# A change to a kernel

A Trainium2 kernel in raw Bass. Each change is traced through the code before it is run; then its result is given, and at the end why.

## The inputs

From the reference program:

~~~python
D_MODEL = 2048
BATCH = 1
SEQ = 256
DEPTH = 2
HEAD_DIM = 128
N_HEADS = D_MODEL // HEAD_DIM
N_SB_HEADS = N_HEADS // 2
N_FOX_HEADS = N_HEADS - N_SB_HEADS
Q_BLOCK = 128
POOL_WINDOWS = (2, 4, 8, 16)
N_POOL_GROUPS = len(POOL_WINDOWS)
POOL_GROUP = D_MODEL // N_POOL_GROUPS
D_FF = ((int(8 * D_MODEL / 3) + 255) // 256) * 256
CONV_WIDTH = 3
N_MOD = 6
EPS = 1e-6
N_ATTN_LAYERS = (DEPTH + 1) // 2
N_POOL_LAYERS = DEPTH // 2
kernel_name = "stickbreak_fox_pool_convffn_adaln"
_drawn_inputs = setup_inputs
def setup_inputs(seed: int = 0) -> dict:
    key = jax.random.key(seed)
    ks = jax.random.split(key, 16)
    n = jax.random.normal
    D, F2 = D_MODEL, 2 * D_FF
    return {
        "x": n(ks[0], (BATCH, SEQ, D), jnp.float32),
        "c": n(ks[1], (BATCH, D), jnp.float32),
        "w_mod": n(ks[2], (DEPTH, D, N_MOD * D), jnp.float32) * (0.5 * D ** -0.5),
        "b_mod": n(ks[3], (DEPTH, N_MOD * D), jnp.float32) * 0.02,
        "norm_gain": 1.0 + 0.1 * n(ks[4], (DEPTH, 2, D), jnp.float32),
        "w_attn_in": n(ks[5], (N_ATTN_LAYERS, D, 3 * D + N_FOX_HEADS), jnp.float32) * D ** -0.5,
        "b_forget": jax.random.uniform(ks[6], (N_ATTN_LAYERS, N_FOX_HEADS), jnp.float32, 1.0, 4.0),
        "w_attn_out": n(ks[7], (N_ATTN_LAYERS, D, D), jnp.float32) * D ** -0.5,
        "w_pool": n(ks[8], (N_POOL_LAYERS, N_POOL_GROUPS, POOL_GROUP, POOL_GROUP), jnp.float32) * POOL_GROUP ** -0.5,
        "pool_scale": 1.0 + 0.1 * n(ks[9], (N_POOL_LAYERS, D), jnp.float32),
        "w_up": n(ks[10], (DEPTH, D, F2), jnp.float32) * D ** -0.5,
        "conv_w": n(ks[11], (DEPTH, CONV_WIDTH, F2), jnp.float32) * CONV_WIDTH ** -0.5,
        "conv_b": n(ks[12], (DEPTH, F2), jnp.float32) * 0.02,
        "w_down": n(ks[13], (DEPTH, D_FF, D), jnp.float32) * D_FF ** -0.5,
        "final_gain": 1.0 + 0.1 * n(ks[14], (D,), jnp.float32),
    }
def setup_inputs(seed=0):
    import zlib
    import numpy as np
    out = dict(_drawn_inputs(seed))
    spreads = {}
    factors = {'conv_b': 7.199}
    for name, (base, spread) in spreads.items():
        noise = np.random.default_rng([zlib.crc32(name.encode()), seed]).standard_normal(out[name].shape)
        drawn = base * np.exp(spread * noise) if base else spread * noise
        out[name] = __import__('jax').numpy.asarray(drawn.astype(out[name].dtype))
    for name, factor in factors.items():
        out[name] = (out[name] * factor).astype(out[name].dtype)
    return out
~~~

## The kernel

This version passes the check below. Parts that the changes do not touch are left out, as marked.

~~~python
from contextlib import ExitStack
import concourse.bass as bass
from concourse import mybir
ALU = mybir.AluOpType
ACT = mybir.ActivationFunctionType
F32 = mybir.dt.float32
F32R = mybir.dt.float32r
AX_X = mybir.AxisListType.X
P = 128
NEG = -1.0e30
EPS = 1e-6
ds = bass.ds
def decoder_trunk(nc, x, c, w_mod, b_mod, norm_gain, w_attn_in, b_forget, w_attn_out, w_pool,
                  pool_scale, w_up, conv_w, conv_b, w_down, final_gain, out):
    _, SEQ, D = x.shape
# ... lines 16 to 18 left out
    NF = b_forget.shape[1]
    HD = 128
    QT = SEQ // P
    KT = D // P
    FT = FF // P
    FT2 = 2 * FT
    assert SEQ == 256 and D == 2048 and LAYERS == 2 and NF == 8 and FT == 44
    SCALE = float(HD) ** -0.5
    NH = D // HD
    NSB = NH - NF
    UNIT_K, UNIT_N = 4, 512
    Q_QKV, Q_OUT, Q_UP, Q_DOWN = 12, 4, 2 * FT // 4, FT // 4
    QUAD_OUT = Q_QKV
    QUAD_FFN = [Q_QKV + Q_OUT, Q_QKV + Q_OUT + Q_UP + Q_DOWN + 1]
# ... lines 33 to 38 stand in the diff
    G_POOL = G_FFN[1] - 4
    CHUNKS = w_mod.shape[2] // 512
    SH1, SC1, G1, SH2, SC2, G2 = [16 * n for n in range(6)]
    with ExitStack() as ctx:
        def sb(name, shape, dt=F32):
            return ctx.enter_context(nc.sbuf_tensor(name, shape, dt))
        def sem(name):
            return ctx.enter_context(nc.semaphore(name))
        x_tok = sb("x_tok", [P, QT, D])
        h_hi = sb("h_hi", [P, KT, SEQ], F32R)
        h_lo = sb("h_lo", [P, KT, SEQ], F32R)
        g_hi = sb("g_hi", [P, 16, SEQ], F32R)
        g_lo = sb("g_lo", [P, 16, SEQ], F32R)
        raw = sb("raw", [P, 4, UNIT_K * UNIT_N])
        w_hi = sb("w_hi", [P, 4, 2, UNIT_N], F32R)
        w_lo = sb("w_lo", [P, 4, 2, UNIT_N], F32R)
        mraw = sb("mraw", [P, 4, 2, 512])
        macc = sb("macc", [P, 2, 2, 512])
        prm = sb("prm", [P, 11 * P])
        mods = sb("mods", [P, LAYERS * 96])
        amul = sb("amul", [P, 2 * LAYERS, KT])
        gps = sb("gps", [P, KT])
        cond = sb("cond", [P, KT])
        ssq = sb("ssq", [P, 2 * LAYERS + 1, QT, 4])
        nrm = sb("nrm", [P, 2 * LAYERS + 1, 4, QT])
        scrap = sb("scrap", [P, 1])
        ident = sb("ident", [P, P])
        ones = sb("ones", [P, P])
        negones = sb("negones", [P, P])
        negtri = sb("negtri", [P, P])
        tri = sb("tri", [P, P])
        keep = sb("keep", [P, 384])
        drop = sb("drop", [P, 384])
        dropf = sb("dropf", [P, 384])
# ... lines 73 to 80 stand in the diff
        Fq = sb("Fq", [P, NF, QT])
        fst = sb("fst", [P, 5, NF, QT])
        ps = ctx.enter_context(nc.psum_tensor("ps", [P, 8, 512], F32))
        xnT = work[:, 0:4096].rearrange("p (k t) -> p k t", k=KT)
        xn_first = raw[:, 2:4, :]
# ... lines 86 to 88 left out
        vv = work[:, 2048:3072].rearrange("p (a n) -> p a n", a=QT)
# ... lines 90 to 92 left out
        zs = work[:, 0:2048].rearrange("p (b a n) -> p b a n", b=2, a=QT)
        xn = work[:, 0:2048].rearrange("p (s a n) -> p s a n", s=2, a=QT)
        tmpn = work[:, 2048:3072].rearrange("p (t n) -> p t n", t=4)
        junk = work[:, 2048:3072].rearrange("p (a n) -> p a n", a=QT)
        gated = work[:, 3072:4096].rearrange("p (a n) -> p a n", a=QT)
# ... lines 98 to 120 left out
        def bank_tile(g2, t):
            return ps[:, 2 * g2 + t // 2, (t % 2) * 256:(t % 2) * 256 + 256]
# ... lines 123 to 129 left out
        s_x = sem("x_landed")
        s_wf = sem("wf_landed")
        raw_landed = [sem(f"raw_landed{n}") for n in range(4)]
# ... lines 133 to 137 left out
        prm_ready = sem("prm_ready")
        x_t = sem("x_transposed")
        x_copied = sem("x_copied")
        cond_s = sem("cond_silu")
        hi_ready = sem("hi_ready")
        lo_ready = sem("lo_ready")
        sub_used = sem("sub_used")
# ... lines 145 to 147 left out
        mod_acc = sem("mod_acc")
# ... lines 149 to 158 left out
        gate_fill = sem("gate_fill")
        gate_ready = sem("gate_ready")
        ms_ready = sem("ms_ready")
        rt_ready = sem("rt_ready")
# ... lines 163 to 170 stand in the diff
        z_done = sem("z_done")
        sb_act = sem("sb_act")
        l_ready = sem("l_ready")
        sp_ready = sem("sp_ready")
# ... lines 175 to 196 left out
        for hg in range(4):
# ... lines 198 to 211 left out
        for pos in sorted(SCHED):
# ... lines 213 to 222 left out
        def qkv_unit(pos):
            hg, j = divmod(pos, 12)
            return (hg, "kqv"[j % 3], j // 3) if hg == 0 else (hg, "kqv"[j // 4], j % 4)
        def qkv_slot(g):
            return 2 if g == 2 else g % 2
# ... lines 228 to 233 left out
        def first_chunk(s):
            return 4 * (s % 2) + s // 2
# ... lines 236 to 241 left out
        for pos in range(POS0, 64):
            for ch, j in mod_at(pos):
                if j == 7:
                    MOD_SUM[next(at for at in (pos + 2, pos + 1, *range(pos + 3, 64)) if at not in MOD_SUM and
                                 not any(k == "o" and n not in (13, 15) for k, n in SCHED.get(at, [])))] = ch
# ... lines 247 to 253 left out
        C_POOL = C_MASKS + sum(1 + (2 << gr) - 1 + 4 + 2 for gr in range(4))
        block = ctx.enter_context(nc.Block())
        @block.sync
        def _(sp):
# ... lines 258 to 263 stand in the diff
                         norm_gain.rearrange("l a (r p) -> (l a r) p", p=P)).then_inc(s_prm, 16)
            for l in range(LAYERS):
                sp.dma_start(prow[0:96, (1 + l) * P:(2 + l) * P], rows(b_mod[l])).then_inc(s_prm, 16)
# ... lines 267 to 286 stand in the diff
            for n, (cg, ks) in enumerate(OUT_UNITS):
                load(QUAD_OUT + n // 4, n % 4,
                     w_attn_out[0, 512 * ks:512 * ks + 512, 512 * cg:512 * cg + 512])
            for l in range(LAYERS):
# ... lines 291 to 294 left out
                for g0, n in BLOCKS:
                    with sp.Fori(0, n) as i:
                        for half in range(2):
                            for ks in range(4):
                                load(q + 2 * i + half, ks,
                                     w_up[l, 512 * ks:512 * ks + 512, ds(half * FF + 512 * g0 + 512 * i, 512)])
                    q += 2 * n
                    if n == 4:
                        with sp.Fori(0, 4) as i:
# ... lines 304 to 313 left out
            for b in range(8):
                k0, a = 4 * (b // 2), b % 2
                sp.wait_ge(y_ready, b + 1)
                sp.dma_start(out[0, a * P:(a + 1) * P, k0 * P:(k0 + 4) * P],
                             o_tok[:, a, k0 * P:(k0 + 4) * P]).then_inc(s_out, 16)
            sp.wait_ge(s_out, 16 * 8)
        @block.gpsimd
        def _(pool):
# ... lines 322 to 332 left out
            def early_piece(c_all, c_l, j):
# ... lines 334 to 338 left out
                else:
                    pool.wait_ge(mod_acc, 14 * c_all + 2 * j - 14)
                land(0, c_l, j, mod_slot(2, j), extra_landed[j - 5] if j >= 5 else mod_landed[j])
            def piece(l, c_all, c_l, j):
                if j < 4:
                    if not (isinstance(c_all, int) and c_all == 0):
                        pool.wait_ge(mod_acc, 14 * c_all + 2 * j - 6)
                elif j == 4:
                    pool.wait_ge(mod_first, 2 * c_all + 2)
                else:
                    pool.wait_ge(mod_acc, 14 * c_all + 2 * j - 8)
# ... lines 350 to 382 left out
            for gr in range(4):
# ... lines 384 to 391 left out
                for c0 in (0, 256):
                    pool.wait_ge(consts, steps[0])
                    const(pool.tensor_tensor(pmat[:, gr, c0:c0 + P], pmat[:, gr, c0:c0 + P], ident[:, :],
                                             ALU.subtract))
            assert steps[0] == C_POOL
            pieces(1, 0, CHUNKS)
        @block.tensor
# ... lines 399 to 405 stand in the diff
                        o = bank_tile(g2, t)
                        wh, wl = (w[:, s, kk, t * P:(t + 1) * P] for w in (w_hi, w_lo))
                        ah, al = act_hi[:, k + kk, :], act_lo[:, k + kk, :]
                        st = first and kk == 0 and t % 2 == 0
                        mm(o, wh, ah, start=st, stop=False, skip_group_check=True)
                        mm(o, wh, al, start=False, stop=False, skip_group_check=True)
                        i = mm(o, wl, ah, start=False, stop=last_half and kk == 1, skip_group_check=True)
                i.then_inc(sub_used, 1)
            def unit(q, j, k0, first, last, act_hi, act_lo, g2, h_need=None):
                for h in range(2):
                    if h_need is not None:
                        pe.wait_ge(hlo_ready, h_need + k0 + 2 * h + 2)
                    sub(q, j, h, k0 + 2 * h, last and h == 1, first and h == 0, act_hi, act_lo, g2)
            def unit_tok(q, j, k0, first, last, act_hi, act_lo, g2, h_need=None):
# ... lines 420 to 426 stand in the diff
                        for a in range(QT):
                            o = ps[:, 2 * g2 + a, :]
                            ah, al = (w[:, k, a * P:(a + 1) * P] for w in (act_hi, act_lo))
                            st = first and h == 0 and kk == 0
                            sp_ = last and h == 1 and kk == 1
                            mm(o, ah, w_hi[:, s, kk, :], start=st, stop=False)
# ... lines 433 to 438 stand in the diff
            def mod_sum(c_all, a, o_written):
                pe.wait_ge(mod_added, c_all + 1)
                if not (isinstance(c_all, int) and c_all == 0):
                    pe.wait_ge(mod_ready, c_all)
                if o_written:
                    pe.wait_ge(o_lo, o_written)
                for t in range(4):
                    i = mm(ps[:, 7, 256 + t:257 + t], macc[:, a, 0, t * P:(t + 1) * P], ones[:, 0:1],
                           start=True, stop=True)
                i.then_inc(mod_red, 1)
            def gate_rows(nth, col):
                for cg, bank in enumerate(GATE_BANKS[nth]):
                    if bank in GATE_BANKS[nth][:cg]:
                        pe.wait_ge(gate_ready, 4 * nth + 1)
                    for t in range(4):
                        i = mm(ps[:, bank, t * P:(t + 1) * P], col(4 * cg + t).to_broadcast([P, P]), ident[:, :],
                               start=True, stop=True)
                    i.then_inc(gate_fill, 1)
            def transposes(n):
                for c in range(4):
                    pe.wait_ge(xn_dve, 4 * n + c - 3)
                    pe.wait_ge(xn_act, 4 * n + c - 3)
                    for p in range(2):
# ... lines 462 to 472 left out
                        i.then_inc(x_t, 1)
            pe.wait_ge(consts, C_IDENT)
            pe.wait_ge(s_c, 16)
            nc.tensor.transpose(ps[:, 7, 0:KT], prow[0:KT, 0:P], ident[0:KT, 0:KT]).then_inc(c_t, 1)
# ... lines 477 to 483 left out
            for b in range(8):
                if b >= 4:
                    pe.wait_ge(x_copied, b - 3)
# ... lines 487 to 491 left out
                i.then_inc(x_t, 1)
            pe.wait_ge(prm_ready, 3)
# ... lines 494 to 515 left out
            def suffix_sums(n):
# ... lines 517 to 521 left out
                mm(z[:, 256:384], negtri[:, :], spn[:, 256:384], start=False, stop=True,
                   skip_group_check=True).then_inc(cum_done, 1)
# ... lines 524 to 531 left out
            def head_out(n, mods_written):
# ... lines 533 to 539 left out
                elif n:
                    pe.wait_ge(o_lo, n)
                pe.wait_ge(mod_ready, mods_written)
                pe.wait_ge(bank1_free, 3 * (n // 4) + 3)
                w = weights_buf(n)
                v0, v1 = (vv[:, a, (n % 4) * HD:(n % 4 + 1) * HD] for a in range(QT))
                mm(out_bank(n), v0, w[:, 0:256], start=True, stop=False)
# ... lines 547 to 562 stand in the diff
                pe.wait_ge(f_dve, 2)
                mm(ps[:, 6, 0:NF], tri[:, :], nls[:, 0, :], start=True, stop=True)
                mm(ps[:, 6, NF:2 * NF], ones[:, :], nls[:, 0, :], start=True, stop=False)
                mm(ps[:, 6, NF:2 * NF], tri[:, :], nls[:, 1, :], start=False, stop=True).then_inc(f_done, 1)
            def attention_steps(pos):
# ... lines 568 to 571 left out
                for kind, n in SCHED.get(pos, []):
                    if kind == "z":
                        scores(n)
                    elif kind == "c":
                        (suffix_sums if n < NSB else flip_probs)(n)
                    else:
                        head_out(n, MODS[pos])
                if mod_sum_at(pos) is not None:
                    ch = mod_sum_at(pos)
                    mod_sum(ch, (ch + 1) % 2, o_before(pos))
# ... lines 582 to 606 stand in the diff
                pos = 48 + n
                if n == 6:
                    pe.wait_ge(mod_ready, 12)
                    pe.wait_ge(att_free, len(ALLOC))
# ... lines 611 to 613 left out
                if ks == 0:
                    group_slot_free(G_OUT + cg)
                pe.wait_ge(o_lo, 4 * (ks + 1))
                unit_tok(QUAD_OUT + n // 4, n % 4, 4 * ks, ks == 0, ks == 3, g_hi, g_lo, cg % 2)
# ... lines 618 to 622 left out
            def mlp(l):
# ... lines 624 to 626 left out
                for g0, n in BLOCKS:
                    last_block = n == 3
                    with_mod = l == 0 or g0 == 0
                    with pe.Fori(0, n) as i:
                        for half in range(2):
                            group_slot_free(g + 2 * i + half)
                            pe.wait_ge(t_ready, KT * nm + 4 * half + 4)
                            for ks in range(4):
                                unit(q + 2 * i + half, ks, 4 * ks, ks == 0, ks == 3, h_hi, h_lo, half,
                                     h_need=KT * nm)
                        if with_mod:
                            pe.wait_ge(t_ready, KT * nm + KT)
# ... lines 639 to 646 left out
                    if not last_block:
                        with pe.Fori(0, 2) as i:
                            for half in range(2):
                                group_slot_free(g + 2 * i + half)
                                for ks in range(4):
                                    if l == 0 and half == 1 and ks == 0:
                                        mod_sum(2 * i + ch, 1, NH)
                                    pe.wait_ge(glo_ready, 2 * (gi + g0 + ks + 1))
# ... lines 655 to 661 left out
                    else:
                        for cg in range(4):
                            group_slot_free(g + cg)
                            for ks in range(3):
# ... lines 666 to 668 left out
                                pe.wait_ge(glo_ready, 2 * (gi + g0 + ks + 1))
# ... lines 670 to 672 left out
            pe.wait_ge(t_ready, 2 * KT)
# ... lines 674 to 677 left out
            def pool_project(gr):
                group_slot_free(G_POOL + gr)
                if gr < 2:
                    pe.wait_ge(t_ready, 2 * KT + 4 * gr + 4)
                unit_tok(QUAD_POOL, gr, 4 * gr, True, True, h_hi, h_lo, gr % 2, h_need=2 * KT)
            def pool_tokens(gr):
                pe.wait_ge(bank0_free, G_POOL + gr + 1)
                pe.wait_ge(bank1_free, G_POOL + gr + 1)
                pe.wait_ge(t_ready, 3 * KT)
# ... lines 687 to 691 left out
                mm(pool_bank(gr, 1), pmat[:, gr, 2 * P:3 * P], z1, start=False, stop=True).then_inc(pool_y, 1)
# ... lines 693 to 706 left out
        @block.scalar
        def _(act):
            def A(o, i, f, **kw):
                return nc.scalar.activation(o, i, f, **kw)
# ... lines 711 to 717 stand in the diff
                      ACT.Copy).then_inc(hi_ready, 1)
            def first_products(c_all, a, red):
                act.wait_ge(*mod_landing(c_all, 0))
                if red is not None:
                    act.wait_ge(mod_red, red)
                for kk in range(2):
                    A(macc[:, a, kk, :], mraw[:, 0, kk, :], ACT.Copy,
                      scale=cond[:, kk:kk + 1]).then_inc(mod_first, 1)
            def squares(n, cg):
                for a in range(QT):
                    if n == 0:
                        act.wait_ge(s_x, 16)
                    else:
                        act.wait_ge(x_done, XD[n] + 2 * cg + a + 1)
                        act.wait_ge(sq_ready, 8 * n + 2 * cg + a - 1)
                    A(raw[:, 2 + a, 512 * cg:512 * cg + 512] if n == 0 else junk[:, a, :],
                      x_tok[:, a, 512 * cg:512 * cg + 512], ACT.Square,
                      accum_out=ssq[:, n, a, cg:cg + 1]).then_inc(sq_ready, 1)
            def root(n):
                act.wait_ge(ms_ready, n + 1)
                A(nrm[:, n, 2, :], nrm[:, n, 1, :], ACT.Sqrt).then_inc(rt_ready, 1)
            def sqrt_table():
                A(scrap[:, :], ones[:, 0:1], ACT.Sqrt)
            def gate_copy(nth, cg):
                row = grow_out if nth == 0 else grow_mlp
                act.wait_ge(gate_fill, 4 * nth + cg + 1)
                A(row[:, 512 * cg:512 * cg + 512], ps[:, GATE_BANKS[nth][cg], :], ACT.Copy).then_inc(gate_ready, 1)
            def normalized(n):
                act.wait_ge(rn_ready, n + 1)
                for c in range(4):
                    if c >= 2:
                        act.wait_ge(x_t, 8 * n + 2 * c - 2)
                    A(xn[:, c % 2, 1, :], x_tok[:, 1, 512 * c:512 * c + 512], ACT.Copy,
                      scale=nrm[:, n, 3, 1:2]).then_inc(xn_act, 1)
            def modulate(n, tiles=range(KT)):
                for t in tiles:
                    act.wait_ge(t_ready, n * KT + t + 1)
                    A(h_hi[:, t, :], tmpn[:, t % 4, :] if n else xnT[:, t, :], ACT.Copy).then_inc(hhi_ready, 1)
            act.wait_ge(c_t, 1)
# ... lines 757 to 762 stand in the diff
                    i = A(prm[:, k * P:k * P + ROWS[k]], ps[:, 4 + b, (k - n0) * P:(k - n0) * P + ROWS[k]],
# ... lines 764 to 786 stand in the diff
                if n >= 2:
                    act.wait_ge(sp_ready, n - 1)
                A(L, z, ACT.Abs).then_inc(sb_act, 1)
                act.wait_ge(sb_act, 2 * n + 1)
                A(L, L, ACT.Exp, scale=-1.0).then_inc(sb_act, 1)
                act.wait_ge(sb_act, 2 * n + 2)
                A(L, L, ACT.Ln, bias=1.0).then_inc(l_ready, 1)
            def softmax_exp(n):
                f = n - NSB
                act.wait_ge(bias_ready, f + 1)
                for a, (lo, hi) in enumerate(((0, P), (P, 384))):
                    A(att[:, f % 4, lo:hi], att[:, f % 4, lo:hi], ACT.Exp, bias=fst[:, 2, f, a:a + 1],
# ... lines 799 to 806 left out
            def stick_weights(n):
                act.wait_ge(att_free, ALLOC[("z", n)] + 1)
                A(weights_buf(n), weights_buf(n), ACT.Exp).then_inc(w_ready, 1)
            def head_hi(n):
                act.wait_ge(o_done, n + 1)
                A(g_hi[:, n, :], out_bank(n), ACT.Copy).then_inc(o_hi, 1)
            def attention_steps(pos):
                if pos == 11:
                    act.wait_ge(f_dve, 1)
                    A(fg[:, 1], fg[:, 0], ACT.Abs).then_inc(f_act, 1)
                    act.wait_ge(f_act, 1)
                    A(fg[:, 2], fg[:, 1], ACT.Exp, scale=-1.0).then_inc(f_act, 1)
                    act.wait_ge(f_act, 2)
                    A(fg[:, 3], fg[:, 2], ACT.Ln, bias=1.0).then_inc(f_act, 1)
                for kind, n in SCHED.get(pos, []):
                    if kind == "z":
                        (softplus_tail if n < NSB else softmax_exp)(n)
                    elif kind == "c" and n < NSB:
                        stick_weights(n)
                    elif kind == "o":
                        head_hi(n)
                for kind, n in SCHED.get(pos, []):
                    if kind == "z" and n >= NSB:
                        softmax_scale(n)
            for pos in range(POS0, 64):
                attention_steps(pos)
                if pos == 54:
                    for cg in range(4):
                        gate_copy(0, cg)
                    act.wait_ge(consts, C_ONES)
                    sqrt_table()
# ... lines 838 to 850 stand in the diff
                        else:
                            act.wait_ge(z_done, 4 * hg)
                    for b, bank_free in enumerate((bank0_free, bank1_free)):
                        A(dst[:, 512 * b:512 * b + 512], ps[:, 2 * qkv_slot(g) + b, :], ACT.Copy,
                          scale=SCALE if kind == "q" else 1.0).then_inc(bank_free, 1)
                n = pos - 48
                if n in (6, 7, 11):
                    squares(1, {6: 0, 7: 1, 11: 2}[n])
            split(16, 1)
            def boundary(n, gates):
# ... lines 861 to 863 left out
                squares(n, 3)
# ... lines 865 to 871 left out
            def conv_last_tap(l, used, dst, first_tile, slot, need):
                act.wait_ge(sub_used, used)
                act.wait_ge(gg_ready, need)
                for t in range(4):
                    A(dst[:, t, :], bank_tile(slot, t), ACT.Identity,
                      scale=prm[:, ds(first_tile + CWcol(l, 2) + t, 1)],
                      bias=prm[:, ds(first_tile + CBcol(l) + t, 1)]).then_inc(conv_act, 1)
            def mlp(l):
                q, g, gi = QUAD_FFN[l], G_FFN[l], 11 * l
                ch = 24 if l == 0 else 44
                for g0, n in BLOCKS:
                    with_mod = l == 0 or g0 == 0
                    with act.Fori(0, n) as i:
# ... lines 885 to 894 left out
                        for b in range(2):
                            act.wait_ge((bank0_free, bank1_free)[b], g + 2 * i + 2)
                            A(yg[:, 2 * b:2 * b + 2, :], yg[:, 2 * b:2 * b + 2, :], ACT.Silu).then_inc(silu_done, 1)
                        for b in range(2):
                            act.wait_ge(gg_ready, 2 * i + (2 * (gi + g0) + b + 2))
                            A(g_hi[:, ds(4 * i + 2 * b, 2), :], yg[:, 2 * b:2 * b + 2, :],
                              ACT.Copy).then_inc(ghi_ready, 1)
# ... lines 902 to 933 left out
            for u in range(4):
                split(QUAD_POOL + (u + 2) // 4, (u + 2) % 4)
                act.wait_ge(sub_used, 8 * QUAD_POOL + 2 * u + 2)
                if u >= 2:
                    act.wait_ge(pool_y, u - 1)
                A(zs[:, u % 2, 0, :], ps[:, 2 * (u % 2), :], ACT.Copy).then_inc(bank0_free, 1)
            for cg in range(3):
                squares(3, cg)
            boundary(3, None)
            mlp(1)
            squares(4, 3)
            root(4)
        @block.vector
        def _(dve):
            V = nc.vector
            steps = [0]
            def step(ins):
                ins.then_inc(dve_step, 1)
                steps[0] += 1
# ... lines 953 to 960 stand in the diff
                                    raw[:, j % 4, h * 1024:(h + 1) * 1024].rearrange("p (k n) -> p k n", k=2),
                                    w_hi[:, s, :, :].bitcast(F32), ALU.subtract).then_inc(lo_ready, 1)
            def piece(c_all, j, a):
                if j:
                    dve.wait_ge(*mod_landing(c_all, j))
                    for kk in range(2):
                        k = 2 * j + kk
                        if j == 1:
                            dve.wait_ge(mod_first, 2 * c_all + kk + 1)
                        else:
                            dve.wait_ge(mod_acc, 14 * c_all + k - 3)
                        V.scalar_tensor_tensor(macc[:, a, kk, :], mod_slot(c_all, j)[:, kk, :], cond[:, k:k + 1],
                                               macc[:, a, kk, :], ALU.mult, ALU.add).then_inc(mod_acc, 1)
                if j == 7:
                    dve.wait_ge(mod_acc, 14 * c_all + 14)
                    V.tensor_tensor(macc[:, a, 0, :], macc[:, a, 0, :], macc[:, a, 1, :],
                                    ALU.add).then_inc(mod_added, 1)
            def mod_bias(c_all, l, c_l):
                dve.wait_ge(mod_red, c_all + 1)
                V.tensor_tensor(mods[:, ds(4 * c_l + 96 * l, 4)], ps[:, 7, 256:260],
                                prm[:, ds(P * (1 + l) + 4 * c_l, 4)], ALU.add).then_inc(mod_ready, 1)
            def norm_stats(n):
                dve.wait_ge(sq_ready, 8 * n + 8)
                step(V.reduce_sum(nrm[:, n, 0, :], ssq[:, n, :, :], AX_X))
                V.tensor_scalar(nrm[:, n, 1, :], nrm[:, n, 0, :], 1.0 / D, EPS, ALU.mult, ALU.add).then_inc(ms_ready, 1)
            def norm_rstd(n):
                dve.wait_ge(rt_ready, n + 1)
                V.reciprocal(nrm[:, n, 3, :], nrm[:, n, 2, :]).then_inc(rn_ready, 1)
                dve.wait_ge(rn_ready, n + 1)
            def norm_gain_vec(n, k0=0, k1=KT):
                l, m = n // 2, n % 2
                dve.wait_ge(mod_ready, k1 // 2 if n == 0 else 24 * l + (20 if m else 8))
                sc = 96 * l + (SC2 if m else SC1)
                step(V.tensor_scalar(amul[:, n, k0:k1], mods[:, sc + k0:sc + k1], 1.0, None, ALU.add))
                step(V.tensor_tensor(amul[:, n, k0:k1], amul[:, n, k0:k1],
                                     prm[:, GAIN + KT * n + k0:GAIN + KT * n + k1], ALU.mult))
            def normalized(n):
                for c in range(4):
                    if c >= 2:
                        dve.wait_ge(x_t, 8 * n + 2 * c - 2)
# ... lines 1001 to 1004 left out
            def scaled(n, t):
                if n == 0:
                    dve.wait_ge(x_copied, t // 2 + 1)
                    src, dst = xnT[:, t, :], xnT[:, t, :]
                else:
                    dve.wait_ge(x_t, 8 * n + t // 2 + 1)
                    src, dst = ps[:, t // 2, (t % 2) * 256:(t % 2) * 256 + 256], tmpn[:, t % 4, :]
                    if t >= 4:
                        dve.wait_ge(hhi_ready, n * KT + t - 3)
                        dve.wait_ge(hlo_ready, n * KT + t - 3)
                V.tensor_scalar(dst, src, amul[:, n, t:t + 1], mods[:, shift_at(n) + t:shift_at(n) + t + 1],
                                ALU.mult, ALU.add).then_inc(t_ready, 1)
            def h_rest(n, t):
                dve.wait_ge(t_ready, n * KT + t + 1)
                dve.wait_ge(hhi_ready, n * KT + t + 1)
                V.tensor_tensor(h_lo[:, t, :], tmpn[:, t % 4, :] if n else xnT[:, t, :],
                                h_hi[:, t, :].bitcast(F32), ALU.subtract).then_inc(hlo_ready, 1)
            def modulate(n, k0=0):
                for t in range(k0, KT + 2):
                    if t < KT:
                        scaled(n, t)
                    if t >= k0 + 2:
                        h_rest(n, t - 2)
            def residual(g, used, slot, row, col, gates, before):
                dve.wait_ge(sub_used, used)
# ... lines 1030 to 1032 left out
                for a in range(QT):
                    V.tensor_tensor(gated[:, a, :], ps[:, 2 * slot + a, :], row[:, ds(col, 512)],
                                    ALU.mult).then_inc((bank0_free, bank1_free)[a], 1)
                for a in range(QT):
# ... lines 1037 to 1080 stand in the diff
                if n >= 2:
                    dve.wait_ge(cum_done, n - 1)
                step(V.scalar_tensor_tensor(spn, att_bank(("z", n)), 0.0, att[:, n % 2, :], ALU.max, ALU.add))
                V.tensor_tensor(spn, spn, keep[:, :], ALU.mult).then_inc(sp_ready, 1)
            def stick_exponent(n):
# ... lines 1086 to 1088 left out
                V.scalar_tensor_tensor(weights_buf(n), att_bank(("z", n)), 0.0, drop[:, :],
                                       ALU.min, ALU.add).then_inc(att_free, 1)
            def softmax_bias(n):
# ... lines 1092 to 1098 left out
                V.tensor_tensor(pb, att_bank(("z", n)), dropf[:, :], ALU.add).then_inc(att_free, 1)
# ... lines 1100 to 1103 left out
                V.tensor_tensor(fst[:, 2, f, :], Fq[:, f, :], fst[:, 1, f, :],
                                ALU.subtract).then_inc(bias_ready, 1)
            def softmax_rsum(n):
                f = n - NSB
                dve.wait_ge(p_exp, 2 * f + 2)
                V.reciprocal(fst[:, 4, f, :], fst[:, 3, f, :]).then_inc(rsum_ready, 1)
            def take_flipped(n):
                dve.wait_ge(cum_done, n + 1)
                dve.wait_ge(o_done, max(n - 3, NSB))
                V.tensor_copy(weights_buf(n), att_bank(("c", n))).then_inc(att_free, 1)
            def head_lo(n):
                dve.wait_ge(o_hi, n + 1)
                V.tensor_tensor(g_lo[:, n, :], out_bank(n), g_hi[:, n, :].bitcast(F32),
                                ALU.subtract).then_inc(o_lo, 1)
            def attention_steps(pos):
                if pos == 10:
                    dve.wait_ge(f_done, 1)
                    dve.wait_ge(s_wf, 32)
# ... lines 1122 to 1138 left out
                for kind, n in todo:
                    if kind == "z" and n < NSB:
                        stick_softplus(n)
                    elif kind == "z":
                        softmax_bias(n)
                for kind, n in todo:
                    if kind == "c" and n >= NSB:
                        take_flipped(n)
                for kind, n in todo:
                    if kind == "z" and n >= NSB:
                        softmax_rsum(n)
                    elif kind == "o":
                        head_lo(n)
            dve.wait_ge(consts, C_MASKS)
            for pos in range(POS0, 64):
                if pos == 14:
                    dve.wait_ge(f_dve, 3)
                attention_steps(pos)
                if mod_sum_at(pos) is not None:
# ... lines 1158 to 1164 stand in the diff
                    norm_gain_vec(1)
                if n in (6, 7, 11, 15):
                    cg = {6: 0, 7: 1, 11: 2, 15: 3}[n]
                    residual(G_OUT + cg, 2 * (pos + 1), cg % 2, grow_out, 512 * cg, cg + 1, 2 * cg if cg else None)
            split(16, 1)
            def conv_taps(l, dst, first_tile, slot, c0):
                for b in range(2):
                    dve.wait_ge(conv_act, c0 + 2 * b + 2)
                    for tap, sh in ((1, 1), (0, 2)):
                        for t in (2 * b, 2 * b + 1):
                            if tap == 0:
                                dve.wait_ge(conv_tap, c0 + t + 1)
                            i = V.scalar_tensor_tensor(
                                dst[:, t, sh:SEQ], bank_tile(slot, t)[:, 0:SEQ - sh],
# ... lines 1179 to 1183 left out
            def mlp(l):
# ... lines 1185 to 1187 left out
                for g0, n in BLOCKS:
                    with_mod = l == 0 or g0 == 0
                    last_block = n == 3
                    with dve.Fori(0, n) as i:
# ... lines 1192 to 1207 left out
                        for b in range(2):
                            dve.wait_ge(ghi_ready, 2 * i + (2 * (gi + g0) + b + 1))
                            V.tensor_tensor(g_lo[:, ds(4 * i + 2 * b, 2), :], yg[:, 2 * b:2 * b + 2, :],
                                            g_hi[:, ds(4 * i + 2 * b, 2), :].bitcast(F32),
                                            ALU.subtract).then_inc(glo_ready, 1)
# ... lines 1213 to 1280 left out
            for u in range(4):
                split(QUAD_POOL + (u + 2) // 4, (u + 2) % 4)
                dve.wait_ge(sub_used, 8 * QUAD_POOL + 2 * u + 2)
                if u >= 2:
                    dve.wait_ge(pool_y, u - 1)
                V.tensor_copy(zs[:, u % 2, 1, :], ps[:, 2 * (u % 2) + 1, :]).then_inc(bank1_free, 1)
# ... lines 1287 to 1293 left out
            for b in range(8):
# ... lines 1295 to 1297 left out
                V.scalar_tensor_tensor(o_tok[:, a, 512 * cg:512 * cg + 512], x_tok[:, a, 512 * cg:512 * cg + 512],
                                       nrm[:, 4, 3, a:a + 1], ps[:, 4 + cg, :], ALU.mult, ALU.mult).then_inc(y_ready, 1)
# ... lines 1300 to 1317 left out
~~~

## The check

Each version is built for the chip and then run in the instruction-level simulator with its race detector on. The run must end, and the outputs must be finite and agree with the reference within bounds. A version can fail by a data race, a semaphore race, a deadlock, NaN or inf, wrong values, a read of memory that it has not written, or a refusal by the build. The simulator fills memory that was never written with NaN and refuses most reads of bytes that still belong to an earlier tile.

## Change 1, to the kernel above

~~~diff
--- before.py
+++ after.py
@@ -33,6 +33,8 @@
     QUAD_POOL = QUAD_FFN[1] - 1
     QUADS = QUAD_FFN[1] + Q_UP + Q_DOWN
     UNITS = 4 * QUADS
+    RAW = 12
+    H0 = 2 * RAW
     BLOCKS = [(0, 4), (4, 4), (8, 3)]
     G_OUT = Q_QKV
     G_FFN = [G_OUT + 4, G_OUT + 4 + 2 * 11 + 12 + 4]
@@ -73,8 +75,6 @@
         pmat = sb("pmat", [P, 4, 384])
         work = sb("work", [P, 6144])
         wf = sb("wf", [P, KT, NF])
-        wf_hi = sb("wf_hi", [P, KT, NF], F32R)
-        wf_lo = sb("wf_lo", [P, KT, NF], F32R)
         bfb = sb("bfb", [P, NF])
         fg = sb("fg", [P, 4, QT, NF])
         nls = sb("nls", [P, QT, NF])
@@ -163,8 +163,6 @@
         t_ready = sem("t_ready")
         hhi_ready = sem("hhi_ready")
         hlo_ready = sem("hlo_ready")
-        wf_split = sem("wf_split")
-        wf_hi_s = sem("wf_hi")
         f_done = sem("f_done")
         f_act = sem("f_act")
         f_dve = sem("f_dve")
@@ -258,6 +256,7 @@
             def rows(v):
                 return v.rearrange("(r p) -> r p", p=P)
             sp.dma_start(prow[0:KT, 0:P], rows(c[0])).then_inc(s_c, 16)
+            sp.dma_start(x_tok[:, :, :], x[0].rearrange("(a p) n -> p a n", p=P)).then_inc(s_x, 16)
             sp.dma_start(prow[PSC:PSC + KT, 0:P], rows(pool_scale[0])).then_inc(s_prm, 16)
             sp.dma_start(prow[FGAIN:FGAIN + KT, 0:P], rows(final_gain)).then_inc(s_prm, 16)
             sp.dma_start(prow[GAIN:GAIN + 64, 0:P],
@@ -267,20 +266,23 @@
                 for i in range(3):
                     sp.dma_start(prow[0:FT2, CWcol(l, i):CWcol(l, i) + P], rows(conv_w[l, i])).then_inc(s_prm, 16)
                 sp.dma_start(prow[0:FT2, CBcol(l):CBcol(l) + P], rows(conv_b[l])).then_inc(s_prm, 16)
-            sp.dma_start(x_tok[:, :, :], x[0].rearrange("(a p) n -> p a n", p=P)).then_inc(s_x, 16)
-            with nc.allow_non_contiguous_dma("the eight forget columns, the bias on every partition"):
-                sp.dma_start(wf[:, :, :], w_attn_in[0, :, 3 * D:3 * D + NF]
-                             .rearrange("(k p) n -> p k n", p=P)).then_inc(s_wf, 16)
-                sp.dma_start(bfb[:, :], b_forget[0:1, :].to_broadcast([P, NF])).then_inc(s_wf, 16)
-            sp.wait_ge(mod_acc, 26)
             def load(q, j, src):
-                if not (isinstance(q, int) and q == 0):
-                    sp.wait_ge(lo_ready, 8 * q + 2 * j - 6)
-                elif j >= 2:
-                    sp.wait_ge(x_t, 8)
+                if isinstance(q, int) and q == 0:
+                    sp.wait_ge(mod_acc, (18, 24, 26, 26)[j])
+                    if j >= 2:
+                        sp.wait_ge(x_t, 8)
+                elif isinstance(q, int) and 4 * q + j < RAW + 4:
+                    sp.wait_ge(sub_used, 8 * q + 2 * j - 6)
+                else:
+                    sp.wait_ge(lo_ready, 8 * q + 2 * j - 6 - H0)
                 sp.dma_start(raw[:, j % 4, :].rearrange("p (k n) -> p k n", k=UNIT_K),
                              src.rearrange("(k p) n -> p k n", p=P)).then_inc(raw_landed[j % 4], 16)
             for pos in range(48):
+                if pos == 4:
+                    with nc.allow_non_contiguous_dma("the eight forget columns, the bias on every partition"):
+                        sp.dma_start(wf[:, :, :], w_attn_in[0, :, 3 * D:3 * D + NF]
+                                     .rearrange("(k p) n -> p k n", p=P)).then_inc(s_wf, 16)
+                        sp.dma_start(bfb[:, :], b_forget[0:1, :].to_broadcast([P, NF])).then_inc(s_wf, 16)
                 hg, kind, ks = qkv_unit(pos)
                 col = {"q": 0, "k": D, "v": 2 * D}[kind] + 512 * hg
                 load(pos // 4, pos % 4, w_attn_in[0, 512 * ks:512 * ks + 512, col:col + 512])
@@ -399,7 +401,7 @@
         def _(pe):
             mm = nc.tensor.matmul
             def sub(q, j, h, k, last_half, first, act_hi, act_lo, g2):
-                pe.wait_ge(lo_ready, 8 * q + 2 * j + h + 1)
+                pe.wait_ge(lo_ready, 8 * q + 2 * j + h + 1 - H0)
                 s = (2 * j + h) % 4
                 for kk in range(2):
                     for t in range(4):
@@ -420,7 +422,7 @@
                 for h in range(2):
                     if h_need is not None:
                         pe.wait_ge(hlo_ready, h_need + k0 + 2 * h + 2)
-                    pe.wait_ge(lo_ready, 8 * q + 2 * j + h + 1)
+                    pe.wait_ge(lo_ready, 8 * q + 2 * j + h + 1 - H0)
                     s = (2 * j + h) % 4
                     for kk in range(2):
                         k = k0 + 2 * h + kk
@@ -433,6 +435,24 @@
                             mm(o, ah, w_lo[:, s, kk, :], start=False, stop=False)
                             i = mm(o, al, w_hi[:, s, kk, :], start=False, stop=sp_)
                     i.then_inc(sub_used, 1)
+            def unit_raw(pos):
+                hg, kind, ks = qkv_unit(pos)
+                slot, j = "kqv".index(kind), pos % 4
+                pe.wait_ge(raw_landed[j], 16 * (pos // 4 + 1))
+                for kk in range(UNIT_K):
+                    k = 4 * ks + kk
+                    pe.wait_ge(t_ready, k + 1)
+                    st, sp_ = ks == 0 and kk == 0, ks == 3 and kk == 3
+                    w = raw[:, j, UNIT_N * kk:UNIT_N * kk + UNIT_N]
+                    if kind == "v":
+                        for a in range(QT):
+                            i = mm(ps[:, 2 * slot + a, :], xnT[:, k, a * P:(a + 1) * P], w, start=st, stop=sp_)
+                    else:
+                        for t in range(4):
+                            i = mm(bank_tile(slot, t), w[:, t * P:(t + 1) * P], xnT[:, k, :],
+                                   start=st and t % 2 == 0, stop=sp_, skip_group_check=True)
+                    if kk % 2:
+                        i.then_inc(sub_used, 1)
             def group_slot_free(g):
                 pe.wait_ge(bank0_free, g - 1)
                 pe.wait_ge(bank1_free, g - 1)
@@ -547,16 +567,11 @@
                 mm(out_bank(n)[:, P:256], v1, w[:, 256:384], start=False, stop=True).then_inc(o_done, 1)
             def forget_logits(cq):
                 if cq == 0:
-                    pe.wait_ge(wf_split, 1)
-                    pe.wait_ge(ms_ready, 1)
-                pe.wait_ge(hlo_ready, 4 * cq + 4)
+                    pe.wait_ge(s_wf, 32)
                 for a in range(QT):
                     for k in range(4 * cq, 4 * cq + 4):
-                        ah, al = (w[:, k, a * P:(a + 1) * P] for w in (h_hi, h_lo))
-                        o = ps[:, 6, a * NF:(a + 1) * NF]
-                        mm(o, ah, wf_hi[:, k, :], start=(k == 0 and a == 0), stop=False, skip_group_check=True)
-                        mm(o, ah, wf_lo[:, k, :], start=False, stop=False, skip_group_check=True)
-                        i = mm(o, al, wf_hi[:, k, :], start=False, stop=(k == KT - 1), skip_group_check=True)
+                        i = mm(ps[:, 6, a * NF:(a + 1) * NF], xnT[:, k, a * P:(a + 1) * P], wf[:, k, :],
+                               start=(k == 0 and a == 0), stop=(k == KT - 1), skip_group_check=True)
                 if cq == 3:
                     i.then_inc(f_done, 1)
             def forget_sums():
@@ -582,25 +597,26 @@
             def qkv_product(pos):
                 hg, kind, ks = qkv_unit(pos)
                 g = 3 * hg + "kqv".index(kind)
-                if ks == 0 and g >= 3:
+                if ks == 0:
                     group_slot_free(g)
                 if kind == "v":
                     unit_tok(pos // 4, pos % 4, 4 * ks, ks == 0, ks == 3, h_hi, h_lo, qkv_slot(g))
                 else:
-                    unit(pos // 4, pos % 4, 4 * ks, ks == 0, ks == 3, h_hi, h_lo, qkv_slot(g),
-                         h_need=0 if hg == 0 else None)
+                    unit(pos // 4, pos % 4, 4 * ks, ks == 0, ks == 3, h_hi, h_lo, qkv_slot(g))
             mod_sum(1, 0, 0)
             for pos in range(POS0):
-                qkv_product(pos)
-                if pos % 3 == 0:
-                    forget_logits(pos // 3)
+                unit_raw(pos)
                 if pos % 3 == 1:
                     mod_sum(2 * (pos // 3) + 2, 1, 0)
+                if pos % 3 == 2:
+                    forget_logits(pos // 3)
                     mod_sum(2 * (pos // 3) + 3, 0, 0)
             pe.wait_ge(consts, C_MASKS)
             for pos in range(POS0, 48):
+                if pos == RAW:
+                    pe.wait_ge(hlo_ready, KT)
                 attention_steps(pos)
-                qkv_product(pos)
+                (unit_raw if pos < RAW else qkv_product)(pos)
                 if pos == 9:
                     forget_logits(3)
             for n, (cg, ks) in enumerate(OUT_UNITS):
@@ -711,7 +727,7 @@
             def split(q, j):
                 act.wait_ge(raw_landed[j % 4], 16 * (q + j // 4 + 1))
                 for h in range(2):
-                    if not (isinstance(q, int) and 8 * q + 2 * j + h < 4):
+                    if not (isinstance(q, int) and 8 * q + 2 * j + h < H0 + 4):
                         act.wait_ge(sub_used, 8 * q + 2 * j + h - 3)
                     A(w_hi[:, (2 * j + h) % 4, :, :],
                       raw[:, j % 4, h * 1024:(h + 1) * 1024].rearrange("p (k n) -> p k n", k=2),
@@ -757,6 +773,9 @@
             A(cond[:, :], ps[:, 7, 0:KT], ACT.Silu).then_inc(cond_s, 1)
             act.wait_ge(cond_s, 1)
             first_products(0, 1, None)
+            for cg in range(4):
+                squares(0, cg)
+            root(0)
             for b, (n0, n1) in enumerate(((0, 4), (4, 8), (8, 11))):
                 act.wait_ge(prm_t, b + 1)
                 for k in range(n0, n1):
@@ -764,23 +783,16 @@
                           ACT.Copy)
                 i.then_inc(prm_ready, 1)
             first_products(1, 0, None)
-            for cg in range(4):
-                squares(0, cg)
-            root(0)
             for b in range(8):
                 act.wait_ge(x_t, b + 1)
                 A(xnT[:, 2 * b:2 * b + 2, :].rearrange("p a n -> p (a n)"), ps[:, b % 4, :],
                   ACT.Copy).then_inc(x_copied, 1)
-            act.wait_ge(s_wf, 32)
-            A(wf_hi[:, :, :], wf[:, :, :], ACT.Copy).then_inc(wf_hi_s, 1)
             for cq in range(4):
                 if cq < 3:
                     first_products(2 * cq + 2, 1, 2 * cq + 1)
                 modulate(0, range(4 * cq, 4 * cq + 4))
-                for n in range(3 if cq < 3 else 2):
-                    if n == 2:
-                        first_products(2 * cq + 3, 0, 2 * cq + 2)
-                    split((3 * cq + n) // 4, (3 * cq + n) % 4)
+                if cq < 3:
+                    first_products(2 * cq + 3, 0, 2 * cq + 2)
             def softplus_tail(n):
                 z, L = att_bank(("z", n)), att[:, n % 2, :]
                 act.wait_ge(z_done, n + 1)
@@ -838,13 +850,15 @@
                 for ch, j in mod_at(pos):
                     if j == 0:
                         first_products(ch, (ch + 1) % 2, ch - 1)
-                if pos < 63:
+                if RAW <= pos + 2 < 65:
                     split((pos + 2) // 4, (pos + 2) % 4)
                 g = qkv_done(pos)
                 if g is not None:
                     hg, kind, _ks = qkv_unit(pos)
                     dst = {"k": kT, "q": qT, "v": vv}[kind].rearrange("p a b -> p (a b)")
                     act.wait_ge(sub_used, 2 * pos + 2)
+                    if pos == 9:
+                        act.wait_ge(hlo_ready, 12)
                     if hg:
                         if kind == "v":
                             act.wait_ge(o_done, 4 * hg)
@@ -953,8 +967,8 @@
                 dve.wait_ge(dve_step, steps[0])
             def split(q, j, halves=(0, 1)):
                 for h in halves:
-                    dve.wait_ge(hi_ready, 8 * q + 2 * j + h + 1)
-                    if not (isinstance(q, int) and 8 * q + 2 * j + h < 4):
+                    dve.wait_ge(hi_ready, 8 * q + 2 * j + h + 1 - H0)
+                    if not (isinstance(q, int) and 8 * q + 2 * j + h < H0 + 4):
                         dve.wait_ge(sub_used, 8 * q + 2 * j + h - 3)
                     s = (2 * j + h) % 4
                     V.tensor_tensor(w_lo[:, s, :, :],
@@ -1037,44 +1051,32 @@
                     dve.wait_ge((bank0_free, bank1_free)[a], g + 1)
                     V.tensor_tensor(x_tok[:, a, ds(col, 512)], x_tok[:, a, ds(col, 512)], gated[:, a, :],
                                     ALU.add).then_inc(x_done, 1)
-            HALF_AT = (5, 6, 7, 8, 12, 13)
             dve.wait_ge(cond_s, 1)
             for ch in range(8):
                 for j in range(8):
                     piece(ch, j, (ch + 1) % 2)
-                    if ch == 1 and j == 1:
+                    if ch == 0 and j == 6:
                         norm_stats(0)
-                    if ch == 1 and j == 3:
+                    if ch == 0 and j == 7:
                         norm_rstd(0)
                         for a in range(QT):
                             V.tensor_scalar(xn_first[:, a, :], x_tok[:, a, :], nrm[:, 0, 3, a:a + 1], None,
                                             ALU.mult).then_inc(xn0_ready, 1)
-                    if ch == 1 and j == 6:
-                        dve.wait_ge(prm_ready, 3)
-                        mod_bias(0, 0, first_chunk(0))
-                    if ch >= 2 and ch % 2 == 0 and j == 2 or ch >= 3 and ch % 2 and j == 6:
+                    if ch % 2 and j == 4:
+                        if ch == 1:
+                            dve.wait_ge(prm_ready, 3)
                         mod_bias(ch - 1, 0, first_chunk(ch - 1))
-                    if ch == 2 and j == 0:
-                        dve.wait_ge(wf_hi_s, 1)
-                        V.tensor_tensor(wf_lo[:, :, :], wf[:, :, :], wf_hi[:, :, :].bitcast(F32),
-                                        ALU.subtract).then_inc(wf_split, 1)
-                    if ch < 2:
-                        continue
-                    cq, at = ch // 2 - 1, 8 * (ch % 2) + j
-                    if at == 2:
-                        norm_gain_vec(0, 4 * cq, 4 * cq + 4)
-                    if 2 <= at < 6:
-                        scaled(0, 4 * cq + at - 2)
-                    if 3 <= at < 7:
-                        h_rest(0, 4 * cq + at - 3)
-                    if at in HALF_AT:
-                        pos, h = 3 * cq + HALF_AT.index(at) // 2, HALF_AT.index(at) % 2
-                        split(pos // 4, pos % 4, (h,))
-            mod_bias(7, 0, first_chunk(7))
-            norm_gain_vec(0, 12, 16)
-            modulate(0, 12)
-            split(2, 1)
-            split(2, 2)
+                if ch % 2:
+                    cq = ch // 2
+                    if cq:
+                        for t in range(4 * cq - 4, 4 * cq):
+                            h_rest(0, t)
+                    mod_bias(ch, 0, first_chunk(ch))
+                    norm_gain_vec(0, 4 * cq, 4 * cq + 4)
+                    for t in range(4 * cq, 4 * cq + 4):
+                        scaled(0, t)
+            for t in range(12, KT):
+                h_rest(0, t)
             def stick_softplus(n):
                 spn = att[:, 2 + n % 2, :]
                 dve.wait_ge(l_ready, n + 1)
@@ -1158,7 +1160,7 @@
                     mod_bias(mod_sum_at(pos), 0, mod_sum_at(pos))
                 for ch, j in mod_at(pos):
                     piece(ch, j, (ch + 1) % 2)
-                if pos < 63:
+                if RAW <= pos + 2 < 65:
                     split((pos + 2) // 4, (pos + 2) % 4)
                 n = pos - 48
                 if n == 14:
~~~

### Trace

**1. Hunks, in order.**
- Constants: `RAW = 12`, `H0 = 24`.
- `wf_hi`, `wf_lo`, `wf_split` and `wf_hi_s` are removed.
- SP: the `x_tok` load moves forward. The `wf`/`bfb` loads move to pos 4. `load` gets new waits on `mod_acc`, `sub_used` and `lo_ready`.
- PE: `lo_ready` targets drop by 24. New `unit_raw` multiplies fp32 `raw` by fp32 `xnT` into banks 0-5. `forget_logits` reads `xnT` and `wf` into bank 6. `qkv_product` loses `h_need`. The loop order around `mod_sum` changes.
- ACT: squares and root of norm 0 move before the parameter copies. Early splits go. `hlo_ready` 12 is added at pos 9.
- DVE: norm 0 moves into chunk 0. `mod_bias`, `scaled` and `h_rest` are regrouped, and early splits go.

**2. Raw slot reuse.** Unit u overwrites the slot of unit u-4.
- u=4 waits `sub_used` 2, so unit 0 is done. u=11 waits 16, so unit 7 is done. u=15 waits 24, so unit 11 is done.
- u=16 is q=4, j=0: `lo_ready` 32-6-24 = 2, which is both halves of unit 12, the first split unit.
- Each `unit_raw` makes two increments (kk=1 and kk=3), so `sub_used` keeps its old total of two per unit.

Reuse is closed by these targets.

**3. First loads.** The single wait of 26 becomes 18, 24, 26, 26. Whether any mod pieces sit in raw slots 0 and 1 depends on `mod_slot`, which is left out. Slots 2 and 3 keep `x_t` 8, so PE has finished reading `xn_first`. Parameter copies precede `first_products(1, 0, None)` on ACT, and `mod_acc` 18 needs that chunk's `mod_first`, so that chain survives.

**4. Split counters.** At pos 10 both engines split unit 12. DVE waits `hi_ready` 24+0+0+1-24 = 1. Sub 28 waits `sub_used` 25, meaning sub 24 is consumed. PE unit 12 waits `lo_ready` 1. The last split is at pos 62, unit 64, as before. The counts agree.

**5. Deadlock over the early chain?**
- DVE chunk 0, after piece 6, waits `sq_ready` 8. ACT reaches the squares after `first_products(0, 1, None)` and needs only `s_x`. `root(0)` needs `ms_ready` 1, already given.
- Chunk 1, j=4: `mod_bias(0)` needs `mod_red` 1. At the end `mod_bias(1)` needs `mod_red` 2, from `mod_sum(1, 0, 0)`, which waits `mod_added` 2 and `mod_ready` 1. Both come earlier. Then `scaled` 0..3.
- Chunk 3: `mod_bias(2)` needs PE's `mod_sum(2)` after units 0 and 1, which need `t_ready` 1..4. `forget_logits(0)` waits `s_wf` 32, and SP issues those loads before `load` of unit 4, so they do not depend on `sub_used`. `mod_sum(3)` needs `mod_ready` 3.
- Chunk 7 follows the same pattern with `mod_sum(6)` after unit 7 and `mod_sum(7)` after unit 8.

No cycle in the printed lines.

**6. Reuse of `xnT`.** `vv` is `work[:, 2048:3072]`, tiles 8..11. The k copy at pos 9 waits `sub_used` 20, so raw units 0..9 and forget sums 0..2 have read tiles 0..11. `act.wait_ge(hlo_ready, 12)` orders DVE's `h_rest` reads of the same tiles. Units 10, 11 and `forget_logits(3)` use tiles 12..15. The exact places of `kT` and `qT` are left out. For `vv`, the new wait closes it.

**7. Operands.** `raw`, `xnT` and `wf` are all fp32, and the kernel already multiplies fp32 `macc` by `ones`. Outputs are at most 512 columns. Bank 6 starts once at k=0, a=0; a=1 finds its bits clear and overwrites, as the Trainium skill's PSUM page describes. `wf` is waited for before use, and DVE still waits `s_wf` 32 before `bfb`. Nothing illegal.

**8. Who held banks 0-3 before unit 0?** The x transposes: b=0..7 go to bank `b % 4`, and ACT reads `ps[:, b % 4, :]` and increments `x_copied`. Last readers are:
- bank 0: b=4, `x_copied` 5
- bank 1: b=5, `x_copied` 6
- banks 2 and 3: `x_copied` 7 and 8

PE's printed waits on it are `pe.wait_ge(x_copied, b - 3)`, reaching 4 at b=7. That covers only the first round.

Previously `unit` waited `hlo_ready` 2 before the first matmul. That implied `hhi_ready`, made by ACT in `modulate`, after all eight copies in ACT's order. This wait is gone for hg 0.

The new waits before the write of bank 0 are:
- `raw_landed[0]` 16: SP waited `mod_acc` 18, inside chunk 1. Its ACT source is `first_products(1, 0, None)`, which stands before the copies.
- `t_ready` 1: `scaled(0, 0)` waited `x_copied` 1. Before it stand `mod_bias(1)` and `norm_gain_vec`, which rest on `mod_red` 2.
- `mod_sum(1, 0, 0)`: `mod_added` 2 and `mod_ready` 1, again without a copy.

So `x_copied` 5 is not implied. Tile 2 brings `x_copied` 2, and the first wait for 5 is `scaled(0, 8)`, in chunk 5. Could `x_t` help? SP waits `x_t` 8 for slots 2 and 3, but that shows the transpose finished, not ACT's copy. `prm_ready` 3 also precedes the copies.

ACT's read of bank 0 for b=4 and PE's write in `unit_raw(0)` are therefore unordered in print. Unit 1 has the same gap on banks 2 and 3. The PSUM page of the Trainium skill calls for semaphore guarding by bank and quadrant, and names a TensorE write against a ScalarE access a collision. Lines 494 to 515 of the PE block are left out; a wait there would alter this, but none is printed.

**9. Banks 4-6.** The parameter transposes were copied before `prm_ready` 3, which PE waits for explicitly. The v group and the forget sums are closed by that line.

**10. Weighing.** Counters, raw reuse and the `xnT` overwrite are consistent. The lost `hlo_ready` wait also carried the release of transpose banks 0-3, and no printed new wait replaces it. In practice the copies may well finish during chunk 1, so values would probably be right, but ordering is absent. The forecast is a data race in PSUM, first on bank 0 or 1 between ACT's x copies and `unit_raw(0)`.

Verdict before the run: it fails with a data race (chance of passing: 36 in 100).

### Result

The version failed with a data race.

~~~text
PsumBankConflict: PSUM bank conflict (core 0): PE WRITE(ps) and the earlier Activation READ(ps) both use PSUM bank 0, partitions 0-31, and nothing orders them: the earlier instruction is Activation instruction #30 and engine PE is only synchronized with Activation instructions through #29.
Prior Instruction I-9259 : ACT Activation wait:S[x_transposed]>=5 out=[dt.float32@work_set+2048:[[6144, 128], [1, 512]]] in=[dt.float32@ps_set:[[4096, 128], [1, 512]], 0, 1, 0] func=ActivationFunctionType.Copy  update:S[x_copied]++1
Current Instruction I-1513 :  PE Matmult wait:S[t_ready]>=1 out=[dt.float32@ps_set:[[4096, 128], [1, 256]]] in=[dt.float32@work_set:[[6144, 128], [1, 256]], dt.float32@raw_set:[[8192, 128], [1, 128]]] start_tensor_calc=True stop_tensor_calc=False tile_size=(128, 128) tile_position=(0, 0) 
~~~

## Trying a fix

Step 8 found this fault: the Activation READ, I-9259, waits `x_transposed` 5, so it is copy `b=4`; PE write I-1513, waiting `t_ready` 1, is `unit_raw(0)`. PE is synchronized through #29, not #30. One `x_copied` 8 wait before all raw units covers banks 0-3.

~~~diff
--- before.py
+++ after.py
@@ -605,4 +605,5 @@
                     unit(pos // 4, pos % 4, 4 * ks, ks == 0, ks == 3, h_hi, h_lo, qkv_slot(g))
             mod_sum(1, 0, 0)
+            pe.wait_ge(x_copied, 8)
             for pos in range(POS0):
                 unit_raw(pos)
~~~

All eight copies increment `x_copied`, so PE cannot write banks 0-3 before ACT has read them. The copies need only transposes that PE issued earlier, so the wait adds no cycle, and it changes no count or space. The remaining risk is a fault hidden behind this one: the left-out places of `att`, `kT` and `qT` against tiles 12..15. Passing looks more likely than not. Chance of passing: 73 in 100.

The patched version passed the check.

The patched version passed, so the run confirms the added order before `unit_raw(0)`; it was not run on a chip. The wait cures the fault. It gives up the overlap of `unit_raw(0)`, which needs only `x_copied` 6, with the copies into tiles 12 to 15. "The copies need only transposes" is false: in ACT's order they also follow `first_products(1, 0, None)`, which waits for its mod piece. The conclusion still holds: `mod_sum(1, 0, 0)`, just before the new wait, waits `mod_added` 2, and that count comes only after those products.

## Why change 1 failed

The rule, from the Trainium skill's PSUM page: accesses by two engines to one PSUM bank and quadrant must be ordered.

The passing kernel ran `unit` with `h_need=0`. Its `hlo_ready` 2 rests on `hhi_ready`, made by ACT after all eight copies, and its `lo_ready` 1 rests on an ACT split after them too. `unit_raw` dropped both.

On a chip. The PSUM page reports an error and wrong reads when a TensorE write and a ScalarE read meet in one bank and quadrant, and an early write would destroy x before it is copied. Whether the timing makes them meet is not run.

The trace in hindsight. The forecast was right, and for the reported cause. Step 8 decided it: it listed the last reader of each transpose bank and found that no printed wait before `unit_raw(0)` implies `x_copied` 5.

Step 8 left open whether the omitted PE lines held a wait; the result settles that none covered the b=4 copy. Step 3 leaned on the unseen `mod_slot`, and step 6 on unseen places of `kT` and `qT`; the patched version keeps both arrangements and passes. Step 8 also named banks 2 and 3 in unit 1, which the message does not report; the wait for 8 covers them in the patched version. "values would probably be right" in step 10 is a guess, not run.

To carry over. When a new consumer path skips a staging step such as a split, list the waits that went with it, and for each PSUM bank it writes find the last earlier access by another engine and a wait that orders the write after it, directly or through other waits.
